# A change to a kernel

A Trainium2 kernel in Tile. Each change is traced through the code before it is run; then its result is given, and at the end why.

## The inputs

From the reference program:

~~~python
D_MODEL = 2048
BATCH = 1
SEQ = 256
DEPTH = 1
A_HEADS = 8
A_HEAD_DIM = 128
A_WIDTH = A_HEADS * A_HEAD_DIM
MOBA_BLOCK = 256
MOBA_TOPK = 3
MOBA_Q_CHUNK = 16
ROPE_THETA = 500000.0
ROPE_DIM = A_HEAD_DIM // 4
R_HEADS = 8
R_KEY_DIM = 128
R_VAL_DIM = 128
R_KWIDTH = R_HEADS * R_KEY_DIM
R_VWIDTH = R_HEADS * R_VAL_DIM
R_CHUNK = 64
N_BRANCH = 2
D_FF = 4 * D_MODEL
D_IN = 3 * A_WIDTH + 2 * R_KWIDTH + 2 * R_VWIDTH + N_BRANCH * D_MODEL
EPS = 1e-6
kernel_name = "hybrid_moba_hgrn2_gated_merge_block"
_drawn_inputs = setup_inputs
def setup_inputs(seed: int = 0) -> dict:
    key = jax.random.key(seed)
    ks = jax.random.split(key, 16)
    f32 = jnp.float32
    def nrm(k, shape, fan_in):
        return jax.random.normal(k, shape, f32) * (fan_in ** -0.5)
    def gain(k, shape):
        return 1.0 + 0.02 * jax.random.normal(k, shape, f32)
    return {
        "x": jax.random.normal(ks[0], (BATCH, SEQ, D_MODEL), f32),
        "w_in": nrm(ks[1], (DEPTH, D_MODEL, D_IN), D_MODEL),
        "b_gate": 0.02 * jax.random.normal(ks[2], (DEPTH, N_BRANCH, D_MODEL), f32),
        "attn_norm_g": gain(ks[3], (DEPTH, D_MODEL)),
        "q_norm_g": gain(ks[4], (DEPTH, A_HEAD_DIM)),
        "k_norm_g": gain(ks[5], (DEPTH, A_HEAD_DIM)),
        "hgrn_lb_logits": 0.5 * jax.random.normal(ks[6], (DEPTH + 1, R_KWIDTH), f32),
        "hgrn_out_norm_g": gain(ks[7], (DEPTH, R_VAL_DIM)),
        "w_up_a": nrm(ks[8], (DEPTH, A_WIDTH, D_MODEL), A_WIDTH),
        "w_up_r": nrm(ks[9], (DEPTH, R_VWIDTH, D_MODEL), R_VWIDTH),
        "w_out": nrm(ks[10], (DEPTH, D_MODEL, D_MODEL), D_MODEL),
        "mlp_norm_g": gain(ks[11], (DEPTH, D_MODEL)),
        "w_mlp1": nrm(ks[12], (DEPTH, D_MODEL, D_FF), D_MODEL),
        "w_mlp2": nrm(ks[13], (DEPTH, D_FF, D_MODEL), D_FF),
    }
def setup_inputs(seed=0):
    import zlib
    import numpy as np
    out = dict(_drawn_inputs(seed))
    spreads = {}
    factors = {'b_gate': 8.0,
     'attn_norm_g': 7.369,
     'q_norm_g': 8.0,
     'k_norm_g': 8.0,
     'hgrn_lb_logits': 2.976,
     'hgrn_out_norm_g': 31.956,
     'mlp_norm_g': 9.127}
    for name, (base, spread) in spreads.items():
        noise = np.random.default_rng([zlib.crc32(name.encode()), seed]).standard_normal(out[name].shape)
        drawn = base * np.exp(spread * noise) if base else spread * noise
        out[name] = jnp.asarray(drawn.astype(out[name].dtype))
    for name, factor in factors.items():
        out[name] = (out[name] * factor).astype(out[name].dtype)
    return out
~~~

## The kernel

This version passes the check below.

~~~python
from contextlib import ExitStack
import numpy as np
import concourse.bass as bass
import concourse.tile as tile
from concourse import mybir
from concourse._compat import with_exitstack
F32 = mybir.dt.float32
F32R = mybir.dt.float32r
I32 = mybir.dt.int32
AF = mybir.ActivationFunctionType
OP = mybir.AluOpType
AX = mybir.AxisListType
P = 128
T = 256
D = 2048
KD = D // P
NH = 8
FF = 8192
EPS = 1e-6
NEG = -1e30
UW = 2048
LEVELS = 8
WARM = 8
@with_exitstack
def layer_kernel(ctx: ExitStack, tc: tile.TileContext, xT, vecs, wv, wm, wg, wu, wo, w1, w2, cf, cm, out):
    nc = tc.nc
    cp = ctx.enter_context(tc.tile_pool(name="const", bufs=1))
    wp = ctx.enter_context(tc.tile_pool(name="weights", bufs=3))
    catp = ctx.enter_context(tc.tile_pool(name="cat", bufs=1))
    gp = ctx.enter_context(tc.tile_pool(name="gen", bufs=20))
    sp = ctx.enter_context(tc.tile_pool(name="small", bufs=3))
    pm = ctx.enter_context(tc.tile_pool(name="pmain", bufs=4, space=bass.MemoryType.PSUM))
    pp = ctx.enter_context(tc.tile_pool(name="pside", bufs=4, space=bass.MemoryType.PSUM))
    cnt = [0]
    def uid(s):
        cnt[0] += 1
        return f"{s}_{cnt[0]}"
    def g4(s, shape=(P, 1024), dt=F32):
        return gp.tile(list(shape), dt, tag="g", name=uid(s))
    def s1(s, dt=F32, n=256):
        return sp.tile([P, n], dt, tag=f"s{n}", name=uid(s), bufs=6 if n == 256 else 3)
    def bank(s, pool=pp):
        return pool.tile([P, 512], F32, tag="b", name=uid(s))
    units = []
    for u in range(16):
        units.append(wv[u])
    for u in range(40):
        units.append(wm[u])
    for u in range(16):
        units.append(wg[u])
    for u in range(16):
        units += [wm[40 + u], wu[u]]
    for u in range(16):
        units.append(wo[u])
    for p in range(2):
        for u in range(32):
            units.append(w1[32 * p + u])
        for u in range(32):
            units.append(w2[32 * p + u])
    split = {}
    raws = {}
    def pieces(u):
        n = 4 if u < 2 else 2 if u < 6 else 1
        w = UW // n
        return [slice(i * w, (i + 1) * w) for i in range(n)]
    def load(u):
        if u >= len(units) or u in raws:
            return
        raws[u] = wp.tile([P, UW], F32, tag="raw", name=f"raw{u}")
        for s in pieces(u):
            if u < 4:
                load_x(u, s)
            nc.sync.dma_start(raws[u][:, s], units[u][:, s])
    xr = []
    def load_x(c, s):
        if s.start == 0:
            xr.append(g4("xr", (P, 4, T)))
        if s.start % 1024 == 0:
            k = slice(s.start // 512, s.start // 512 + 2)
            nc.sync.dma_start(xr[c][:, k, :], xT[c][:, k, :])
    def cut(u):
        if u >= len(units):
            return
        hi = wp.tile([P, UW], F32R, tag="hi", name=f"hi{u}")
        lo = wp.tile([P, UW], F32R, tag="lo", name=f"lo{u}")
        raw = raws[u]
        for s in pieces(u):
            if u < 4:
                parts_of_x(range(4 * u + s.start // 512, 4 * u + s.stop // 512))
            nc.scalar.activation(hi[:, s], raw[:, s], AF.Copy)
            nc.vector.tensor_sub(lo[:, s], raw[:, s], hi[:, s].bitcast(F32))
        split[u] = (hi, lo)
    AHEAD = 2
    done = [0]
    def unit():
        u = done[0]
        done[0] += 1
        load(u + AHEAD)
        cut(u + AHEAD)
        return split.pop(u)
    side = []
    budget = [0.0]
    def step(allow=2.8):
        budget[0] = min(allow, budget[0] + allow)
        for s in list(side[:2]):
            if budget[0] <= 0:
                break
            c = next(s, None)
            if c is None:
                side.remove(s)
            else:
                budget[0] -= c
    def drain():
        while side:
            for s in list(side):
                if next(s, None) is None:
                    side.remove(s)
    NV = 16 + 16 + 32 + 3 + 16
    vt = cp.tile([P, NV], F32, name="vt")
    nc.scalar.dma_start(vt, vecs)
    warm = gp.tile([P, 512], F32R, tag="g", name="warm")
    nc.vector.memset(warm.bitcast(F32), 0.0)
    pwarm = bank("pwarm")
    for i in range(WARM):
        nc.tensor.matmul(pwarm, warm[:, :P], warm, start=True, stop=True)
    first = cp.tile([P, 1], F32, name="first")
    nc.scalar.activation(first, warm[:, :1].bitcast(F32), AF.Copy)
    for u in range(3):
        load(u)
    cft = cp.tile([P, 128 + 256], F32, name="cft")
    rope = cp.tile([32, 512], F32, name="rope")
    cmt = cp.tile([P, 128 + 5 * 64], I32, name="cmt")
    def load_consts():
        nc.sync.dma_start(cft, cf[:, :384])
        nc.sync.dma_start(rope, cf[:32, 384:896])
        nc.sync.dma_start(cmt, cm)
    ident = cft[:, :128]
    cmask = cft[:, 128:384]
    g_in = vt[:, 0:16]
    g_mlp = vt[:, 16:32]
    b_gate = vt[:, 32:64].rearrange("p (a k) -> p a k", a=2)
    g_q, g_k, g_o = (vt[:, 64 + i : 65 + i] for i in range(3))
    lbl = vt[:, 67:83].rearrange("p (a h) -> p a h", a=2)
    ones_r = cp.tile([P, P], F32R, name="ones_r")
    nc.vector.memset(ones_r.bitcast(F32), 1.0)
    ones = cp.tile([P, P], F32, name="ones")
    nc.vector.memset(ones, 1.0)
    eps_t = cp.tile([P, 1], F32, name="eps_t")
    nc.vector.memset(eps_t, EPS)
    lsc_t = cp.tile([P, 1], F32, name="lsc_t")
    nc.vector.memset(lsc_t, float(-0.5 * np.log(128.0)))
    xcat = catp.tile([P, KD, 512], F32R, tag="cat", name="xcat")
    def parts_of_x(ks):
        for k in ks:
            src = xr[k // 4][:, k % 4, :]
            nc.scalar.activation(xcat[:, k, :T], src, AF.Copy, scale=g_in[:, k : k + 1])
            nc.vector.scalar_tensor_tensor(
                xcat[:, k, T:], src, g_in[:, k : k + 1], xcat[:, k, :T].bitcast(F32), op0=OP.mult, op1=OP.subtract
            )
    for u in range(2):
        cut(u)
    def rms_rows(ps, dst, n):
        nc.scalar.activation(dst, ps, AF.Sqrt, scale=1.0 / n, bias=eps_t)
        nc.vector.reciprocal(dst, dst)
    rstd = cp.tile([P, T], F32, name="rstd")
    rcol = cp.tile([P, 2], F32, name="rcol")
    lb = cp.tile([P, 2, NH], F32, name="lb")
    def prepare():
        acc = g4("acc", (P, 4, T))
        for c in range(4):
            if c == 0:
                nc.scalar.activation(acc, xr[0], AF.Square)
            else:
                sq = g4("xsq", (P, 4, T))
                nc.scalar.activation(sq, xr[c], AF.Square)
                nc.vector.tensor_add(acc, acc, sq)
            if c % 2:
                yield 1.2 * c
        ssum = cp.tile([P, T], F32, name="ssum")
        nc.vector.tensor_reduce(ssum, acc.rearrange("p k t -> p t k"), axis=AX.X, op=OP.add)
        yield 1.2
        ps = bank("ps_ss")
        for t in range(2):
            nc.tensor.matmul(ps[:, t : t + 1], ssum[:, t * P : (t + 1) * P], ones[:, :1], start=True, stop=True)
        rms_rows(ps[:, :2], rcol, D)
        ps = bank("ps_ss")
        nc.tensor.matmul(ps[:, :T], ones, ssum, start=True, stop=True)
        rms_rows(ps[:, :T], rstd, D)
        yield 2.2
        lbm = cp.tile([P, NH], F32, name="lbm")
        lbe = cp.tile([P, 2, NH], F32, name="lbe")
        nc.vector.tensor_max(lbm, lbl[:, 0, :], lbl[:, 1, :])
        for i in range(2):
            nc.vector.tensor_sub(lbe[:, i, :], lbl[:, i, :], lbm)
        nc.scalar.activation(lbe, lbe, AF.Exp)
        nc.vector.tensor_add(lbm, lbe[:, 0, :], lbe[:, 1, :])
        nc.vector.reciprocal(lbm, lbm)
        nc.vector.tensor_mul(lb[:, 0, :], lbe[:, 0, :], lbm)
        nc.vector.tensor_scalar(lb[:, 1, :], lb[:, 0, :], -1.0, 1.0, op0=OP.mult, op1=OP.add)
        yield 1.0
    vv, ii = [[g4(n, (P, 1024)) for _ in range(2)] for n in ("v", "i")]
    def leave(c, pst):
        for t in range(2):
            dst = (vv if c < 2 else ii)[t][:, (c % 2) * 512 : (c % 2 + 1) * 512]
            nc.scalar.activation(dst, pst[t], AF.Copy, scale=rcol[:, t : t + 1])
    full = []
    for c in range(4):
        pst = [bank(f"pv{t}", pm) for t in range(2)]
        for q in range(4):
            hi, lo = unit()
            hi, lo = (x.rearrange("p (k f) -> p k f", k=4) for x in (hi, lo))
            for k in range(4):
                kk = 4 * q + k
                for t in range(2):
                    xh = xcat[:, kk, t * P : (t + 1) * P]
                    xl = xcat[:, kk, T + t * P : T + (t + 1) * P]
                    nc.tensor.matmul(pst[t], xh, hi[:, k, :], start=(kk == 0), stop=False)
                    nc.tensor.matmul(pst[t], xh, lo[:, k, :], start=False, stop=False)
                    nc.tensor.matmul(pst[t], xl, hi[:, k, :], start=False, stop=(kk == KD - 1))
            if c == 0 and q == 3:
                load_consts()
                side.append(prepare())
            step(3.6)
            if q == 3 and full:
                leave(*full.pop())
        full.append((c, pst))
    leave(*full.pop())
    def ws(parts, pst=None):
        pst = pst if pst is not None else bank("pw", pm)
        n = len(parts)
        for i, (h, l, cat) in enumerate(parts):
            if i == 0:
                nc.tensor.matmul(pst, h, cat, start=True, stop=False)
            nc.tensor.matmul(pst[:, T:], l, cat[:, :T], start=False, stop=False)
            if i > 0:
                nc.tensor.matmul(pst, h, cat, start=False, stop=(i == n - 1))
        return pst
    def unit_parts(hi, lo, cats, off=0):
        return [
            (hi[:, off + k * P : off + (k + 1) * P], lo[:, off + k * P : off + (k + 1) * P], c)
            for k, c in enumerate(cats)
        ]
    def summed(pst, dst):
        c = s1("cross")
        nc.scalar.activation(c, pst[:, T:], AF.Copy)
        nc.vector.tensor_add(dst, pst[:, :T], c)
    xcats = [xcat[:, k, :] for k in range(KD)]
    def project(dst):
        pst = ws(unit_parts(*unit(), xcats))
        s = s1("s")
        summed(pst, s)
        nc.vector.tensor_mul(dst, s, rstd)
    def to_parts(dst, src, lo_engine=None):
        nc.scalar.activation(dst[0], src, AF.Copy)
        nc.vector.tensor_sub(dst[1], src, dst[0].bitcast(F32))
    orc = [None] * NH
    oac = [None] * NH
    ro = [None] * 2
    def recur(g, q, f):
        sg = g4("rsg", (P, 4, T))
        nc.scalar.activation(sg, q, AF.Sigmoid)
        nc.scalar.activation(f, f, AF.Sigmoid)
        nc.vector.tensor_mul(q, q, sg)
        yield 1.2
        for h in range(4):
            hh = 4 * g + h
            nc.vector.tensor_scalar(
                f[:, h, :], f[:, h, :], lb[:, 1, hh : hh + 1], lb[:, 0, hh : hh + 1], op0=OP.mult, op1=OP.add
            )
        ks = g4("rks", (P, 4, T))
        nc.vector.tensor_scalar(ks, f, -1.0, 1.0, op0=OP.mult, op1=OP.add)
        sd = g4("rsd", (P, 8, P))
        nc.gpsimd.memset(sd, 0.0)
        yield 1.5
        for b in range(2):
            pd = bank("pd")
            for i in range(4):
                h, t = divmod(4 * b + i, 2)
                c = slice(t * P, (t + 1) * P)
                nc.tensor.matmul(pd[:, i * P : (i + 1) * P], ks[:, h, c], q[:, h, c], start=True, stop=True)
            nc.vector.copy_predicated(
                sd[:, 4 * b : 4 * b + 4, :],
                cmt[:, None, :128].to_broadcast([P, 4, P]),
                pd.rearrange("p (a t) -> p a t", a=4),
            )
        qp = g4("rqp", (P, 4, T))
        nc.vector.tensor_mul(qp, q, f)
        yield 2.3
        sx = g4("rsx", (P, 4, P))
        tot = f.rearrange("p h t -> p (h t)")
        for lv in range(LEVELS):
            h2 = 1 << lv
            nb = P // (2 * h2)
            pd = bank("pd")
            if lv < 7:
                for h in range(4):
                    for t in range(2):
                        i = 2 * h + t
                        if lv < 5:
                            c = slice(t * P, (t + 1) * P)
                            rhs = qp[:, h, c].rearrange("p (n a j) -> p n a j", a=2, j=h2)[:, :, 1, :]
                            nc.tensor.matmul(
                                pd[:, i * 64 : (i + 1) * 64].rearrange("p (n j) -> p n j", j=h2),
                                ks[:, h, c], rhs, start=True, stop=True,
                            )
                            continue
                        for n in range(nb):
                            at = n * 2 * h2
                            c = t * P + at
                            nc.tensor.matmul(
                                pd[at : at + h2, i * h2 : (i + 1) * h2],
                                ks[:, h, c : c + h2], qp[:, h, c + h2 : c + 2 * h2], start=True, stop=True,
                            )
                if lv < 5:
                    mk = cmt[:, 128 + 64 * lv : 192 + 64 * lv].rearrange("p (n j) -> p n j", j=h2)
                    dst = sd.rearrange("p i (n a j) -> p i n a j", a=2, j=h2)[:, :, :, 1, :]
                    nc.vector.copy_predicated(
                        dst,
                        mk[:, None, :, :].to_broadcast([P, 8, nb, h2]),
                        pd.rearrange("p (i n j) -> p i n j", i=8, j=h2),
                    )
                else:
                    for n in range(nb):
                        at = n * 2 * h2
                        nc.scalar.activation(
                            sd[at : at + h2, :, at + h2 : at + 2 * h2],
                            pd[at : at + h2, : 8 * h2].rearrange("p (i j) -> p i j", i=8), AF.Copy,
                        )
                kv = ks.rearrange("p h (n a j) -> p (h n) a j", a=2, j=h2)
                qv = qp.rearrange("p h (n a j) -> p (h n) a j", a=2, j=h2)
                tv = tot.rearrange("p (n a) -> p n a", a=2)
                n = kv.shape[1]
                nc.vector.tensor_mul(kv[:, :, 0, :], kv[:, :, 0, :], tv[:, :, 1:2].to_broadcast([P, n, h2]))
                nc.vector.tensor_mul(qv[:, :, 1, :], qv[:, :, 1, :], tv[:, :, 0:1].to_broadcast([P, n, h2]))
                nt = sp.tile([P, n], F32, tag="tot" if n > 256 else "tots", name=uid("tot"), bufs=2)
                nc.vector.tensor_mul(nt, tv[:, :, 0], tv[:, :, 1])
                tot = nt
                yield 2.2
            else:
                for h in range(4):
                    nc.tensor.matmul(
                        pd[:, h * P : (h + 1) * P], ks[:, h, :P], qp[:, h, P:], start=True, stop=True
                    )
                nc.scalar.activation(sx, pd.rearrange("p (h t) -> p h t", h=4), AF.Copy)
                yield 0.1
        o = g4("ro", (P, 4, T))
        for b in range(2):
            po = bank("po")
            for j in range(2):
                h = 2 * b + j
                hc = slice((4 * g + h) * P, (4 * g + h + 1) * P)
                nc.tensor.matmul(po[:, j * T : j * T + P], ii[0][:, hc], sd[:, 2 * h, :], start=True, stop=True)
                nc.tensor.matmul(po[:, j * T + P : (j + 1) * T], ii[0][:, hc], sx[:, h, :], start=True, stop=False)
                nc.tensor.matmul(
                    po[:, j * T + P : (j + 1) * T], ii[1][:, hc], sd[:, 2 * h + 1, :], start=False, stop=True
                )
            nc.scalar.activation(o[:, 2 * b : 2 * b + 2, :], po.rearrange("p (h t) -> p h t", h=2), AF.Copy)
        ro[g] = o
        yield 0.1
    def head_rms(x, log_scale=0.0):
        sq = g4("sq", (P, 4, T))
        nc.scalar.activation(sq, x, AF.Square)
        yield 0.1
        sh = g4("sqh", (P, 4, T), F32R)
        nc.scalar.activation(sh, sq, AF.Copy)
        sl = g4("sql", (P, 4, T), F32R)
        nc.vector.tensor_sub(sl, sq, sh.bitcast(F32))
        yield 1.2
        for b in range(2):
            pb = bank("pb")
            hs = slice(2 * b, 2 * b + 2)
            nc.tensor.matmul(pb, ones_r, sh[:, hs, :], start=True, stop=False)
            nc.tensor.matmul(pb, ones_r, sl[:, hs, :], start=False, stop=True)
            nc.scalar.activation(
                sq[:, hs, :], pb.rearrange("p (h t) -> p h t", h=2), AF.Ln, scale=1.0 / P, bias=eps_t
            )
        nc.scalar.activation(sq, sq, AF.Exp, scale=-0.5, bias=log_scale)
        yield 0.1
        return sq
    def recur_out(g, sg):
        o = ro[g]
        rs = yield from head_rms(o)
        nc.vector.scalar_tensor_tensor(o, o, g_o, rs, op0=OP.mult, op1=OP.mult)
        nc.vector.tensor_mul(o, o, sg)
        yield 2.3
        for b in range(2):
            oc = g4("orc", (P, 2, 512), F32R)
            to_parts((oc[:, :, :T], oc[:, :, T:]), o[:, 2 * b : 2 * b + 2, :])
            for j in range(2):
                orc[4 * g + 2 * b + j] = oc[:, j, :]
        yield 1.2
    shuf = [(i + 16) % 32 for i in range(32)]
    def rotate(x):
        r = gp.tile([32, 4, T], F32, tag="g", name=uid("rot"))
        nc.vector.stream_shuffle(r, x[:32], shuf)
        nc.vector.tensor_mul(x[:32], x[:32], rope[:, None, :T].to_broadcast([32, 4, T]))
        yield 2.3
        nc.vector.tensor_mul(r, r, rope[:, None, T:].to_broadcast([32, 4, T]))
        nc.vector.tensor_add(x[:32], x[:32], r)
        yield 2.3
    def attend(g, q, k):
        rq = yield from head_rms(q, lsc_t)
        nc.vector.scalar_tensor_tensor(q, q, g_q, rq, op0=OP.mult, op1=OP.mult)
        yield 1.2
        yield from rotate(q)
        rk = yield from head_rms(k)
        nc.vector.scalar_tensor_tensor(k, k, g_k, rk, op0=OP.mult, op1=OP.mult)
        yield 1.2
        yield from rotate(k)
        nmx = sp.tile([P, 8], F32, tag="c8", name=uid("nmx"), bufs=8)
        sm = sp.tile([P, 8], F32, tag="c8", name=uid("sm"), bufs=8)
        pt = []
        l0 = g4("l0", (P, 4, P))
        l1 = g4("l1", (P, 4, T))
        for t, l in ((0, l0), (1, l1)):
            w = (t + 1) * P
            mk = cmask[:, T - w :]
            per = 512 // w
            for b in range(4 // per):
                pl = bank("pl")
                for j in range(per):
                    h = b * per + j
                    nc.tensor.matmul(
                        pl[:, j * w : (j + 1) * w], q[:, h, t * P : (t + 1) * P], k[:, h, :w], start=True, stop=True
                    )
                nc.vector.tensor_add(
                    l[:, b * per : (b + 1) * per, :],
                    pl.rearrange("p (h s) -> p h s", h=per),
                    mk[:, None, :].to_broadcast([P, per, w]),
                )
            c = slice(4 * t, 4 * t + 4)
            nc.vector.tensor_reduce(nmx[:, c], l, axis=AX.X, op=OP.max, negate=True)
            for h in range(4):
                i = 4 * t + h
                nc.scalar.activation(
                    l[:, h, :], l[:, h, :], AF.Exp, bias=nmx[:, i : i + 1], accum_out=sm[:, i : i + 1]
                )
            yield 1.5 * (t + 1)
            nc.vector.reciprocal(sm[:, c], sm[:, c])
            nc.vector.tensor_mul(l, l, sm[:, c][:, :, None].to_broadcast([P, 4, w]))
            yield 0.6 * (t + 1) + 0.2
            for s in range(t + 1):
                ptr = bank("ptr")
                for h in range(4):
                    nc.tensor.transpose(ptr[:, h * P : (h + 1) * P], l[:, h, s * P : (s + 1) * P], ident)
                d = g4("pt", (P, 4, P))
                nc.scalar.activation(d, ptr.rearrange("p (h t) -> p h t", h=4), AF.Copy)
                pt.append(d)
            yield 0.1
        for b in range(2):
            po = bank("po")
            for j in range(2):
                h = 2 * b + j
                hc = slice((4 * g + h) * P, (4 * g + h + 1) * P)
                nc.tensor.matmul(po[:, j * T : j * T + P], vv[0][:, hc], pt[0][:, h, :], start=True, stop=True)
                nc.tensor.matmul(po[:, j * T + P : (j + 1) * T], vv[0][:, hc], pt[1][:, h, :], start=True, stop=False)
                nc.tensor.matmul(po[:, j * T + P : (j + 1) * T], vv[1][:, hc], pt[2][:, h, :], start=False, stop=True)
            oc = g4("oac", (P, 2, 512), F32R)
            to_parts((oc[:, :, :T], oc[:, :, T:]), po.rearrange("p (h t) -> p h t", h=2))
            for j in range(2):
                oac[4 * g + 2 * b + j] = oc[:, j, :]
        yield 1.2
    for g in range(2):
        q = g4("rq", (P, 4, T))
        f = g4("rf", (P, 4, T))
        for d in (q, f):
            for h in range(4):
                project(d[:, h, :])
                step()
        side.append(recur(g, q, f))
    for g in range(2):
        sg = g4("sgr", (P, 4, T))
        for h in range(4):
            project(sg[:, h, :])
            step()
        nc.scalar.activation(sg, sg, AF.Sigmoid)
        side.append(recur_out(g, sg))
    for g in range(2):
        q = g4("aq", (P, 4, T))
        k = g4("ak", (P, 4, T))
        for d in (q, k):
            for h in range(4):
                project(d[:, h, :])
                step()
        side.append(attend(g, q, k))
    ga = []
    for j in range(KD):
        if j % 4 == 0:
            gt = g4("ga", (P, 4, T))
        project(gt[:, j % 4, :])
        ga.append(gt[:, j % 4, :])
        step()
    drain()
    mcat = []
    for j in range(KD):
        gr = s1("gr")
        project(gr)
        sig = nc.scalar.activation(gr, gr, AF.Sigmoid, bias=b_gate[:, 1, j : j + 1])
        with tc.issue_after(sig.ins):
            nc.scalar.activation(ga[j], ga[j], AF.Sigmoid, bias=b_gate[:, 0, j : j + 1])
        hi, lo = unit()
        pr = ws(unit_parts(hi, lo, orc, 1024))
        pa = ws(unit_parts(hi, lo, oac, 0))
        r = s1("r")
        summed(pr, r)
        nc.vector.tensor_mul(r, r, gr)
        a = s1("a")
        summed(pa, a)
        nc.vector.tensor_mul(a, a, ga[j])
        nc.vector.tensor_add(a, a, r)
        if j % 2 == 0:
            mt = g4("mcat", (P, 2, 512), F32R)
        to_parts((mt[:, j % 2, :T], mt[:, j % 2, T:]), a)
        mcat.append(mt[:, j % 2, :])
    x2 = []
    for c in range(4):
        t = g4("x2", (P, 4, T))
        nc.gpsimd.dma_start(t, xT[c])
        x2.append(t)
    x2cat = catp.tile([P, KD, 512], F32R, tag="cat", name="x2cat")
    acc2 = s1("acc2")
    for j in range(KD):
        pst = ws(unit_parts(*unit(), mcat))
        d = x2[j // 4][:, j % 4, :]
        nc.vector.tensor_add(d, pst[:, :T], d)
        nc.vector.tensor_add(d, pst[:, T:], d)
        nc.scalar.activation(x2cat[:, j, :T], d, AF.Copy, scale=g_mlp[:, j : j + 1])
        nc.vector.scalar_tensor_tensor(
            x2cat[:, j, T:], d, g_mlp[:, j : j + 1], x2cat[:, j, :T].bitcast(F32), op0=OP.mult, op1=OP.subtract
        )
        if j == 0:
            nc.scalar.activation(acc2, d, AF.Square)
        else:
            sq = s1("sq2")
            nc.scalar.activation(sq, d, AF.Square)
            nc.vector.tensor_add(acc2, acc2, sq)
    rstd2 = cp.tile([P, T], F32, name="rstd2")
    x2cats = [x2cat[:, k, :] for k in range(KD)]
    acc = [[g4("acc", (P, 1024)) for _ in range(2)] for _ in range(2)]
    def turn(c):
        for t in range(2):
            ptr = bank("px")
            for j in range(4):
                nc.tensor.transpose(ptr[:, j * P : (j + 1) * P], x2[c][:, j, t * P : (t + 1) * P], ident)
            nc.scalar.activation(acc[t][c // 2][:, (c % 2) * 512 : (c % 2 + 1) * 512], ptr, AF.Copy)
    for half in range(2):
        ucat = []
        for j in range(32):
            pst = ws(unit_parts(*unit(), x2cats))
            if half == 0 and j == 0:
                ps2 = bank("ps_ss2")
                nc.tensor.matmul(ps2[:, :T], ones, acc2, start=True, stop=True)
                rms_rows(ps2[:, :T], rstd2, D)
            if half == 0 and 1 <= j <= 4:
                turn(j - 1)
            t = s1("t")
            summed(pst, t)
            nc.vector.scalar_tensor_tensor(t, t, 0.0, rstd2, op0=OP.max, op1=OP.mult)
            u2 = s1("u2")
            nc.scalar.activation(u2, t, AF.Square)
            if j % 2 == 0:
                ut = g4("ucat", (P, 2, 512), F32R)
            to_parts((ut[:, j % 2, :T], ut[:, j % 2, T:]), u2)
            ucat.append(ut[:, j % 2, :])
        for b in range(4):
            pst = [bank(f"py{t}", pm) for t in range(2)]
            for q in range(8):
                hi, lo = (w.rearrange("p (k f) -> p k f", k=4) for w in unit())
                for k in range(4):
                    kk = 4 * q + k
                    for t in range(2):
                        uh = ucat[kk][:, t * P : (t + 1) * P]
                        ul = ucat[kk][:, T + t * P : T + (t + 1) * P]
                        nc.tensor.matmul(pst[t], uh, hi[:, k, :], start=(kk == 0), stop=False)
                        nc.tensor.matmul(pst[t], uh, lo[:, k, :], start=False, stop=False)
                        nc.tensor.matmul(pst[t], ul, hi[:, k, :], start=False, stop=(kk == 31))
            for t in range(2):
                d = acc[t][b // 2][:, (b % 2) * 512 : (b % 2 + 1) * 512]
                nc.vector.tensor_add(d, pst[t], d)
                if half == 1:
                    (nc.scalar if t else nc.sync).dma_start(out[t, :, b * 512 : (b + 1) * 512], d)
def _consts():
    pos = np.arange(T, dtype=np.float32)
    inv = np.float32(500000.0) ** (-np.arange(0, 32, 2, dtype=np.float32) / np.float32(32))
    ang = (pos[:, None] * inv[None, :].astype(np.float32)).astype(np.float32)
    cos, sin = np.cos(ang).astype(np.float32).T, np.sin(ang).astype(np.float32).T
    cf = np.zeros((P, 896), np.float32)
    cf[:, :128] = np.eye(P, dtype=np.float32)
    i = np.arange(P)
    cf[:, 256:384] = np.where(i[None, :] <= i[:, None], 0.0, NEG)
    cf[:32, 384:640] = np.concatenate([cos, cos])
    cf[:32, 640:896] = np.concatenate([-sin, sin])
    cm = np.zeros((P, 128 + 5 * 64), np.int32)
    cm[:, :128] = np.eye(P)
    for lv in range(5):
        h = 1 << lv
        for c in range(64):
            b = (c // h) * 2 * h
            cm[b : b + h, 128 + 64 * lv + c] = 1
    return cf, cm
def _ws(w):
    k, f = w.shape
    return np.ascontiguousarray(w.reshape(k // P, P, f // P, P).transpose(2, 1, 0, 3))
def kernel(**inputs):
    import concourse.bacc as bacc
    from concourse.bass_utils import run_bass_kernel_spmd
    a = {n: np.asarray(v) for n, v in inputs.items()}
    w_in = a["w_in"][0]
    cols = {}
    at = 0
    for n, w in zip(("qa", "ka", "va", "qr", "fr", "ir", "gr", "ga", "gb"), [1024] * 7 + [2048] * 2):
        cols[n] = w_in[:, at : at + w]
        at += w
    wv = np.concatenate([cols["va"], cols["ir"]], axis=1)
    wv = wv.reshape(4, 4, P, 4, 512).transpose(3, 0, 2, 1, 4).reshape(16, P, UW)
    tiles = {n: _ws(cols[n]).reshape(-1, P, UW) for n in ("qa", "ka", "qr", "fr", "gr", "ga", "gb")}
    wm = np.concatenate(
        [tiles[n][4 * g : 4 * g + 4] for g in range(2) for n in ("qr", "fr")]
        + [tiles["gr"]]
        + [tiles[n][4 * g : 4 * g + 4] for g in range(2) for n in ("qa", "ka")]
        + [tiles["gb"]]
    )
    wu = np.stack([_ws(a["w_up_a"][0]), _ws(a["w_up_r"][0])], axis=2).reshape(16, P, UW)
    wo = _ws(a["w_out"][0]).reshape(16, P, UW)
    w1 = _ws(a["w_mlp1"][0]).reshape(64, P, UW)
    w2 = a["w_mlp2"][0].reshape(2, 8, 4, P, 4, 512).transpose(0, 4, 1, 3, 2, 5).reshape(64, P, UW)
    vecs = np.concatenate(
        [
            a["attn_norm_g"].reshape(16, P).T,
            a["mlp_norm_g"].reshape(16, P).T,
            a["b_gate"].reshape(32, P).T,
            a["q_norm_g"].reshape(P, 1),
            a["k_norm_g"].reshape(P, 1),
            a["hgrn_out_norm_g"].reshape(P, 1),
            a["hgrn_lb_logits"].reshape(16, P).T,
        ],
        axis=1,
    )
    xT = a["x"][0].T.reshape(4, 4, P, T).transpose(0, 2, 1, 3)
    cf, cm = _consts()
    arrays = {
        "xT": xT, "vecs": vecs, "wv": wv, "wm": wm, "wg": tiles["ga"], "wu": wu, "wo": wo,
        "w1": w1, "w2": w2, "cf": cf, "cm": cm,
    }
    arrays = {n: np.ascontiguousarray(v) for n, v in arrays.items()}
    nc = bacc.Bacc("TRN2", target_bir_lowering=False, num_devices=1)
    args = [
        nc.dram_tensor(n, v.shape, mybir.dt.from_np(v.dtype), kind="ExternalInput").ap() for n, v in arrays.items()
    ]
    out = nc.dram_tensor("out", (2, P, D), F32, kind="ExternalOutput").ap()
    with tile.TileContext(nc) as tc:
        layer_kernel(tc, *args, out)
    r = run_bass_kernel_spmd(nc, [arrays], core_ids=[0])
    got = np.asarray(r.results[0]["out"])
    return got.reshape(1, T, D)
~~~

## The check

Each version is built for the chip and then run in the instruction-level simulator with its race detector on. The run must end, and the outputs must be finite and agree with the reference within bounds. A version can fail by a data race, a semaphore race, a deadlock, NaN or inf, wrong values, a read of memory that it has not written, or a refusal by the build. The simulator fills memory that was never written with NaN and refuses most reads of bytes that still belong to an earlier tile. Tile gives a tile its slot at its first write; tiles of one tag take their slots in the order in which the code first writes them, while other ready work may be reordered; a deadlock over slots is found when the kernel is built.

## Change 1, to the kernel above

~~~diff
--- before.py
+++ after.py
@@ -52,11 +52,14 @@
         units += [wm[40 + u], wu[u]]
     for u in range(16):
         units.append(wo[u])
-    for p in range(2):
-        for u in range(32):
-            units.append(w1[32 * p + u])
-        for u in range(32):
-            units.append(w2[32 * p + u])
+    for p in range(4):
+        for u in range(16):
+            units.append(w1[16 * p + u])
+        for b in range(4):
+            at = 32 * (p // 2) + 8 * b
+            w = w2[at : at + 8].rearrange("(u s) p f -> s p u f", s=2)[p % 2]
+            for q in range(4):
+                units.append(w[:, :, q * 512 : (q + 1) * 512])
     split = {}
     raws = {}
     def pieces(u):
@@ -70,7 +73,10 @@
         for s in pieces(u):
             if u < 4:
                 load_x(u, s)
-            nc.sync.dma_start(raws[u][:, s], units[u][:, s])
+            if len(units[u].shape) == 2:
+                nc.sync.dma_start(raws[u][:, s], units[u][:, s])
+            else:
+                nc.sync.dma_start(raws[u].rearrange("p (u f) -> p u f", u=4), units[u])
     xr = []
     def load_x(c, s):
         if s.start == 0:
@@ -537,22 +543,23 @@
     rstd2 = cp.tile([P, T], F32, name="rstd2")
     x2cats = [x2cat[:, k, :] for k in range(KD)]
     acc = [[g4("acc", (P, 1024)) for _ in range(2)] for _ in range(2)]
-    def turn(c):
-        for t in range(2):
-            ptr = bank("px")
-            for j in range(4):
-                nc.tensor.transpose(ptr[:, j * P : (j + 1) * P], x2[c][:, j, t * P : (t + 1) * P], ident)
-            nc.scalar.activation(acc[t][c // 2][:, (c % 2) * 512 : (c % 2 + 1) * 512], ptr, AF.Copy)
-    for half in range(2):
+    def turn(b):
+        for j in range(4):
+            ptr = bank("pt")
+            for t in range(2):
+                a = acc[t][b // 2][:, (b % 2) * 512 + j * P : (b % 2) * 512 + (j + 1) * P]
+                nc.tensor.transpose(ptr[:, t * P : (t + 1) * P], a, ident)
+            d = x2[b][:, j, :]
+            nc.vector.tensor_add(d, ptr[:, :T], d)
+            (nc.scalar if j % 2 else nc.sync).dma_start(out[4 * b + j], d)
+    for part in range(4):
         ucat = []
-        for j in range(32):
+        for j in range(16):
             pst = ws(unit_parts(*unit(), x2cats))
-            if half == 0 and j == 0:
+            if part == 0 and j == 0:
                 ps2 = bank("ps_ss2")
                 nc.tensor.matmul(ps2[:, :T], ones, acc2, start=True, stop=True)
                 rms_rows(ps2[:, :T], rstd2, D)
-            if half == 0 and 1 <= j <= 4:
-                turn(j - 1)
             t = s1("t")
             summed(pst, t)
             nc.vector.scalar_tensor_tensor(t, t, 0.0, rstd2, op0=OP.max, op1=OP.mult)
@@ -564,21 +571,25 @@
             ucat.append(ut[:, j % 2, :])
         for b in range(4):
             pst = [bank(f"py{t}", pm) for t in range(2)]
-            for q in range(8):
-                hi, lo = (w.rearrange("p (k f) -> p k f", k=4) for w in unit())
+            for q in range(4):
+                hi, lo = (w.rearrange("p (u k f) -> p k u f", u=4, k=4) for w in unit())
                 for k in range(4):
                     kk = 4 * q + k
                     for t in range(2):
                         uh = ucat[kk][:, t * P : (t + 1) * P]
                         ul = ucat[kk][:, T + t * P : T + (t + 1) * P]
-                        nc.tensor.matmul(pst[t], uh, hi[:, k, :], start=(kk == 0), stop=False)
-                        nc.tensor.matmul(pst[t], uh, lo[:, k, :], start=False, stop=False)
-                        nc.tensor.matmul(pst[t], ul, hi[:, k, :], start=False, stop=(kk == 31))
+                        nc.tensor.matmul(pst[t], uh, hi[:, k], start=(kk == 0), stop=False)
+                        nc.tensor.matmul(pst[t], uh, lo[:, k], start=False, stop=False)
+                        nc.tensor.matmul(pst[t], ul, hi[:, k], start=False, stop=(kk == 15))
+                if part == 3 and q == 0 and b > 0:
+                    turn(b - 1)
             for t in range(2):
                 d = acc[t][b // 2][:, (b % 2) * 512 : (b % 2 + 1) * 512]
-                nc.vector.tensor_add(d, pst[t], d)
-                if half == 1:
-                    (nc.scalar if t else nc.sync).dma_start(out[t, :, b * 512 : (b + 1) * 512], d)
+                if part == 0:
+                    nc.scalar.activation(d, pst[t], AF.Copy)
+                else:
+                    nc.vector.tensor_add(d, pst[t], d)
+    turn(3)
 def _consts():
     pos = np.arange(T, dtype=np.float32)
     inv = np.float32(500000.0) ** (-np.arange(0, 32, 2, dtype=np.float32) / np.float32(32))
@@ -623,7 +634,8 @@
     wu = np.stack([_ws(a["w_up_a"][0]), _ws(a["w_up_r"][0])], axis=2).reshape(16, P, UW)
     wo = _ws(a["w_out"][0]).reshape(16, P, UW)
     w1 = _ws(a["w_mlp1"][0]).reshape(64, P, UW)
-    w2 = a["w_mlp2"][0].reshape(2, 8, 4, P, 4, 512).transpose(0, 4, 1, 3, 2, 5).reshape(64, P, UW)
+    w2 = _ws(a["w_mlp2"][0]).reshape(16, P, 4, UW)
+    w2 = np.ascontiguousarray(w2.reshape(16, P, 2, 2, UW).transpose(2, 0, 3, 1, 4)).reshape(64, P, UW)
     vecs = np.concatenate(
         [
             a["attn_norm_g"].reshape(16, P).T,
@@ -647,9 +659,9 @@
     args = [
         nc.dram_tensor(n, v.shape, mybir.dt.from_np(v.dtype), kind="ExternalInput").ap() for n, v in arrays.items()
     ]
-    out = nc.dram_tensor("out", (2, P, D), F32, kind="ExternalOutput").ap()
+    out = nc.dram_tensor("out", (16, P, T), F32, kind="ExternalOutput").ap()
     with tile.TileContext(nc) as tc:
         layer_kernel(tc, *args, out)
     r = run_bass_kernel_spmd(nc, [arrays], core_ids=[0])
     got = np.asarray(r.results[0]["out"])
-    return got.reshape(1, T, D)
+    return np.ascontiguousarray(got.reshape(D, T).T)[None]
~~~

### Trace

1. Hunks in order.
   - `units`: four parts of 16 `w1` slabs and 16 strided `w2` views.
   - `load`: a branch on the unit's rank; it writes tag "raw".
   - `turn`: now transposes `acc` into tag "b" (pool pside), adds into `x2`, and stores to `out`.
   - Part loop: 16 `ucat` blocks, i.e. 8 tiles of tag "g". The old `turn(j - 1)` call is gone.
   - Second matmul loop: 4 units per `b`, a strided `hi[:, k]`, stop at 15, and `turn(b - 1)` in part 3.
   - `acc` is first written by a Copy in part 0; `turn(3)` comes at the end.
   - Host: a new `w2` order, `out` as (16, 128, 256), and a final transpose.

2. Does the host `w2` order match the view? `_ws` gives (feature block 16, k row 128, k block 64, feature 128). The reshape splits the 64 k blocks into 2 halves × 2 × 16 blocks, with UW = 16·128. `transpose(2, 0, 3, 1, 4)` makes slab index 32·half + 2·fblock + s. For p=0, b=0, `at` = 0, so slabs 0..7 are fblocks 0..3 with s = 0,1. `"(u s) p f -> s p u f"` with `[p % 2]` picks s and leaves (128, 4, 2048). For p=3, b=3, `at` = 32+24 = 56, so slabs 56..63 with s=1 are half 1, fblocks 12..15, k blocks 48..63. Those are part 3's k blocks, and they match `w1[16 * p + u]`, blocks 48..63.

3. Does each q slice carry the right k blocks? `w[:, :, q*512:(q+1)*512]` holds k blocks 4q..4q+3 of each of four feature blocks, shape (128, 4, 512). The DMA destination `raws[u].rearrange("p (u f) -> p u f", u=4)` is (128, 4, 512), which covers all 2048 columns. The SBUF side steps partitions only in dim 0. The runs are 2 KiB and there are 512 per DMA, far below the 65,535 descriptors per engine that the Trainium skill's DMA page gives as the limit. `pieces(u)` for these late units is one slice, so the new branch issues one DMA.

4. `"p (u k f) -> p k u f"` with u=4, k=4 leaves f=128. `hi[:, k]` is (128, 4, 128) with steps 512 and 1. Column u·128+f of `pst[t]` is feature 512b + 128u + f, and row kk = 4q+k is multiplied with `ucat[kk]`. Is a three-dimensional moving operand against a flat 512-wide output accepted? `nc.tensor.matmul(pb, ones_r, sh[:, hs, :], ...)` already has that shape pair, and recur's `rhs` already has gaps between its runs. There are 512 moving elements and one 2 KiB bank. All three parts are legal.

5. Units consumed against units listed: 16 in the j loop, then 4·4 in the b loop, per part, total 128. The old count was 2·(32+32) = 128. The order w1, then b, then q is the same in both places. `unit` still loads and cuts two ahead, and the guards on `len(units)` end it.

6. Accumulation: `start=(kk == 0)` applies to the first matmul of each bank, and kk=15 closes with the `xl`-style third matmul. Does a transpose in `turn(b - 1)`, issued while the b group is open after q=0, clear that group's bits? The group sits in pool pmain and `ptr = bank("pt")` in pside; pools of 4 and 4 banks are disjoint, and the skill's PSUM page limits a clear to the bank written. Two transposes go to columns 0..127 and 128..255 of one bank. The second may clear bits but not data, and both simply overwrite. The read is `ptr[:, :T]`, exactly the 256 columns written.

7. Who writes `acc` before its first read? The old `turn` seeded it; that writer is gone. In part 0, `nc.scalar.activation(d, pst[t], AF.Copy)` runs for b=0..3 and t=0,1, writing each tile's two 512 halves. Parts 1 to 3 add. In part 3, b=1, q=0 calls `turn(0)`, after b=0's adds in the code, so Tile's tracking puts the transposes after them. `turn(3)` follows the last adds. Each feature block is finished when it is turned.

8. Residual: `x2[c][:, j, :]` holds x plus the w_out product, feature major. `x2cat` and `acc2` read it long before `turn` overwrites it. A transpose of `acc` (tokens by features) gives features by tokens, and t fills columns t·128. `nc.vector.tensor_add(d, ptr[:, :T], d)` has one PSUM input and one SBUF input, with (128, 256) shapes. `out[4 * b + j]` is (128, 256). `got.reshape(D, T).T` gives (256, 2048), then a leading 1. The residual is counted once: the seed was removed from `acc`.

9. Slots of tag "g": 20 of 4 KiB. `x2` now lives to the end. Could that leave too few? In part 0: `x2` 4, `mcat` 8 until the w_out matmuls end, and `ucat` 8, making 20. `acc`'s 4 tiles are first written after the part-0 `ucat` and need `mcat` slots, which depend only on earlier matmuls. From there on: `x2` 4 + `acc` 4 + `ucat` 8 = 16. Part 1's first four `ucat` tiles take the spare slots. The fifth needs a part-0 tile, whose last reader is b=3 of part 0, earlier on TensorE and dependent on no part-1 tile. The same holds for parts 2 and 3.

10. Would slots handed out in rotation, rather than from a free pool, meet the live `x2`? In the passing version `acc` tiles, first written at j=1..4, sat among the `ucat` tiles and outlived them while half 1 reused slots. A strict rotation would have stuck there, so released slots are reused as they come free.

11. Queues: output stores now sit on sync among weight loads. The store for `turn(0)` waits for a VectorE add, which waits for transposes after q=0 of b=1, whose unit was loaded earlier. For their `raw` slots, later loads wait only for cuts of earlier units. There is no cycle. On the scalar queue, the store waits for the same add, and that add does not need a later ScalarE instruction.

12. Names: `w`, `at`, `b`, `q` in the `units` loop are plain locals; `pieces`, `attend` and `recur` assign their own. `bank("pt")` gets a unique name from `uid`. The rms of `acc2` at part 0, j=0 is unchanged.

13. Nothing found fails. The riskiest new access is the strided `w2` view with its `hi[:, k]` read, closed by the index match in steps 2 to 4; next is the longer `x2` lifetime, closed by the 16 of 20 slots. The forecast is that the change passes.

Verdict before the run: it passes the check (chance of passing: 90 in 100).

### Result

The version passed the check. It also gave the right result on a Trainium2 chip.

## Why change 1 passed

A near version deadlocked:

~~~text
DeadlockException: Deadlock detected!
Tile acc_532_6150 (needed by I-7952, InstActivation from kernel.py::588) is waiting for a slot of tag 'g' of pool 'gen' (bufs=20); all of that tag's slots are held by ucat_541_6204, ucat_550_6301, ucat_559_6398, ucat_568_6495, ucat_577_6592, ucat_586_6689, ucat_595_6786, ucat_604_6883, ucat_613_6980, ucat_622_7077, ucat_631_7174, ucat_640_7271, ucat_649_7368, ucat_658_7465, ucat_667_7562, ucat_676_7659, x2_496_5405, x2_497_5407, x2_498_5409, x2_499_5411.
[cut]
~~~

From that version to this one:

~~~diff
--- before.py
+++ after.py
@@ -53,11 +53,12 @@
     for u in range(16):
         units.append(wo[u])
-    for p in range(2):
-        for u in range(32):
-            units.append(w1[32 * p + u])
+    for p in range(4):
+        for u in range(16):
+            units.append(w1[16 * p + u])
         for b in range(4):
-            for q in range(8):
-                w = w2[32 * p + 8 * b : 32 * p + 8 * b + 8].rearrange("(u s) p f -> s p u f", s=2)
-                units.append(w[q // 4][:, :, (q % 4) * 512 : (q % 4 + 1) * 512])
+            at = 32 * (p // 2) + 8 * b
+            w = w2[at : at + 8].rearrange("(u s) p f -> s p u f", s=2)[p % 2]
+            for q in range(4):
+                units.append(w[:, :, q * 512 : (q + 1) * 512])
     split = {}
     raws = {}
@@ -552,9 +553,9 @@
             nc.vector.tensor_add(d, ptr[:, :T], d)
             (nc.scalar if j % 2 else nc.sync).dma_start(out[4 * b + j], d)
-    for half in range(2):
+    for part in range(4):
         ucat = []
-        for j in range(32):
+        for j in range(16):
             pst = ws(unit_parts(*unit(), x2cats))
-            if half == 0 and j == 0:
+            if part == 0 and j == 0:
                 ps2 = bank("ps_ss2")
                 nc.tensor.matmul(ps2[:, :T], ones, acc2, start=True, stop=True)
@@ -571,5 +572,5 @@
         for b in range(4):
             pst = [bank(f"py{t}", pm) for t in range(2)]
-            for q in range(8):
+            for q in range(4):
                 hi, lo = (w.rearrange("p (u k f) -> p k u f", u=4, k=4) for w in unit())
                 for k in range(4):
@@ -580,10 +581,10 @@
                         nc.tensor.matmul(pst[t], uh, hi[:, k], start=(kk == 0), stop=False)
                         nc.tensor.matmul(pst[t], uh, lo[:, k], start=False, stop=False)
-                        nc.tensor.matmul(pst[t], ul, hi[:, k], start=False, stop=(kk == 31))
-                if half == 1 and q == 0 and b > 0:
+                        nc.tensor.matmul(pst[t], ul, hi[:, k], start=False, stop=(kk == 15))
+                if part == 3 and q == 0 and b > 0:
                     turn(b - 1)
             for t in range(2):
                 d = acc[t][b // 2][:, (b % 2) * 512 : (b % 2 + 1) * 512]
-                if half == 0:
+                if part == 0:
                     nc.scalar.activation(d, pst[t], AF.Copy)
                 else:
~~~

The easiest place to break was tag "g", `bufs=20`. `turn` now reads `x2` in the last quarter of the loop, so its 4 tiles stay live beside `acc` and `ucat`. The near version had `for j in range(32):`, which makes 16 `ucat` tiles before any write of `acc` under `if half == 0:`. Those 16 plus 4 `x2` tiles fill all 20 slots. The `ucat` tiles are freed only after all four `b` groups have read them, while the first group must be copied into `acc`. `x2` is freed only by `turn`, which needs `acc`. The message names exactly this: `acc_532_6150` waits for a slot, and the listed holders are 16 `ucat` and 4 `x2` tiles.

`for j in range(16):` leaves 8 `ucat` tiles per part, so 4 + 8 = 12 slots are held when `acc` is first written. With `acc` it is 16, and part 1 starts on the 4 left over. The kernel before the change held 16 `ucat` and 4 `acc`, but its `turn` ran at `1 <= j <= 4` and released `x2` early.

The deciding rule, from the message and the task's Tile terms: a tile needs a free slot at its first write.

The trace in hindsight. The forecast was right. Step 9 decided it, with 4 `x2` + 4 `acc` + 8 `ucat` = 16 of 20. Step 10 is false in "first written at j=1..4": `turn(j - 1)` with `acc[t][c // 2]` first writes the four tiles at j=1 and j=3, two each; j=2 and j=4 fill second halves. Its conclusion stands, and the near run's message supports it by naming the tiles that hold the slots rather than a turn in rotation. The result settles the doubts of steps 2 to 4 on the reordered `w2` and the strided moving operand, and of step 11 on a queue cycle.

To carry over. When a change moves the last read of long-lived tiles past a loop that allocates from the same tag, count every tile live at the next first write against `bufs`, and check that the release of a holder does not itself depend on that write.
